# A change to a kernel

A Trainium2 kernel in raw Bass. Each change is traced through the code before it is run; then its result is given, and at the end why.

## The inputs

From the reference program:

~~~python
D_MODEL = 1024
BATCH = 1
SEQ = 1024
DEPTH = 1
GRID_W = 64
MEM_TOKENS = 256
MLSTM_HEADS = 4
MLSTM_QK_DIM = 64
MLSTM_V_DIM = 128
MLSTM_CHUNK = 64
MLSTM_CONV = 5
NA_HEADS = 8
NA_HEAD_DIM = 32
NA_WIN_ROWS = 8
NA_WIN_COLS = 16
MEM_HEADS = 4
MEM_HEAD_DIM = 64
N_BRANCH = 3
D_FF = 4 * D_MODEL
EPS = 1e-6
MLSTM_QK_W = MLSTM_HEADS * MLSTM_QK_DIM
MLSTM_V_W = MLSTM_HEADS * MLSTM_V_DIM
NA_W = NA_HEADS * NA_HEAD_DIM
MEM_W = MEM_HEADS * MEM_HEAD_DIM
IN_SPLITS = (2 * MLSTM_QK_W, MLSTM_V_W, MLSTM_V_W, 2 * MLSTM_HEADS, 2 * MLSTM_HEADS,
             3 * NA_W, MEM_W, N_BRANCH * D_MODEL)
D_IN = sum(IN_SPLITS)
A_DK = 128
A_DV = 128
A_HEADS = D_MODEL // (2 * A_DV)
CONV_K = 4
B_DK = 128
B_DV = 128
B_HEADS = D_MODEL // (2 * B_DV)
ROPE_BASE = 10000.0
CHUNK = 64
N_GROUPS = 8
EXPERTS_PER_GROUP = 8
N_EXPERTS = N_GROUPS * EXPERTS_PER_GROUP
TOP_K = 2
D_EXPERT = 256
A_QK = A_HEADS * A_DK
A_V = A_HEADS * A_DV
A_CONV = 2 * A_QK + A_V
B_QK = B_HEADS * B_DK
def setup_inputs(seed=0):
    out = dict(first_inputs(seed))
    for name, value in second_inputs(seed + 1).items():
        if name != "x":
            out[name + "_2"] = value
    return out
def setup_inputs(seed=0):
    import zlib
    import numpy as np
    out = dict(_drawn_inputs(seed))
    spreads = {}
    factors = {'conv_b': 4.02,
     'b_igate': 8.0,
     'g_na_q': 4.163,
     'g_na_k': 4.412,
     'rpb': 4.382,
     'g_mem': 4.277,
     'g_mem_q': 4.787,
     'g_mem_k': 6.107,
     'attn_norm_2': 3.197,
     'norm_a_2': 6.521,
     'norm_b_2': 8.0,
     'ffn_norm_2': 4.17,
     'final_norm_2': 2.868}
    for name, (base, spread) in spreads.items():
        noise = np.random.default_rng([zlib.crc32(name.encode()), seed]).standard_normal(out[name].shape)
        drawn = base * np.exp(spread * noise) if base else spread * noise
        out[name] = jnp.asarray(drawn.astype(out[name].dtype))
    for name, factor in factors.items():
        out[name] = (out[name] * factor).astype(out[name].dtype)
    return out
~~~

## The kernel

This version passes the check below. Parts that the changes do not touch are left out, as marked.

~~~python
import itertools
import math
from contextlib import ExitStack
import numpy as np
import concourse.bass as bass
from concourse import mybir
ALU = mybir.AluOpType
ACT = mybir.ActivationFunctionType
AX = mybir.AxisListType
F32 = mybir.dt.float32
I32 = mybir.dt.int32
U32 = mybir.dt.uint32
F32R = mybir.dt.float32r
P = 128
BANK = 512
D = 1024
S = 1024
KT = D // P
TT = S // P
MEM = 256
EPS = 1e-6
D_FF = 4096
# ... lines 23 to 29 left out
HALF = BANK // 2
class Steps:
    def __init__(self, nc, ctx, name):
        self.sem = ctx.enter_context(nc.semaphore(name))
        self.count = 0
# ... lines 35 to 44 left out
    def __init__(self, nc, ctx, io):
        self.nc, self.io, self.ctx = nc, io, ctx
        self.psum = ctx.enter_context(nc.psum_tensor("banks", [P, 8, BANK], F32))
        self.raw = ctx.enter_context(nc.sbuf_tensor("raw_weights", [P, KT, HALF], F32))
        self.raw_landed = ctx.enter_context(nc.semaphore("raw_weights_landed"))
        self.used = ctx.enter_context(nc.semaphore("weights_used"))
        self.chunks = weight_chunks(io)
        self.loaded = 0
        self.consts_landed = ctx.enter_context(nc.semaphore("consts_landed"))
        self.n_consts = 0
        self.k = {}
        self.upper_done = ctx.enter_context(nc.semaphore("weights_upper_parts_done"))
        self.split_done = ctx.enter_context(nc.semaphore("weights_split"))
    def bank(self, i, n=BANK, parts=P):
        return self.psum[0:parts, i, 0:n]
    def sb(self, mem, name, shape, dt=F32):
# ... lines 61 to 77 left out
    def parts(self, j):
        return [self.split_ring[:, (j + (j >= C_DOWN)) % RING, i, :, :] for i in range(2)]
# ... lines 80 to 91 left out
    def wait_split(self, pe, j):
        pe.wait_ge(self.split_done, j + 1)
def wide(ap):
    return ap.rearrange("p (a b) n -> p a (b n)", b=2)
def take_upper(engine, dst, src):
    return engine.tensor_copy(dst.bitcast(F32R), src)
def take_lower(engine, dst, whole, upper):
    return engine.tensor_tensor(dst.bitcast(F32R), whole, upper, ALU.subtract)
# ... lines 100 to 104 left out
C_QK, C_V, C_O, C_NAQK, C_NAV, C_MEMKV = range(0, 12, 2)
# ... lines 106 to 108 left out
C_FFN = C_OUT + 4
ORD = 2
C_DOWN = C_FFN + ORD
C_IN2 = C_DOWN + 16
# ... lines 113 to 139 left out
    eng.dma_start(c.k[name][tuple(slice(None) for _ in shape)], c.io["k_" + name]).then_inc(landed, 16)
# ... lines 141 to 156 left out
def first_norm(c, name, tiles, n_split, hT, needed, others, w_if):
    nc, n, upper = c.nc, len(tiles), hT[0]
    XS, XN, NB, SOON = 3, 2, 4, 4
    with ExitStack() as mem:
# ... lines 161 to 174 left out
        copied = c.sem(mem, name + "_copied")
# ... lines 176 to 178 left out
        V = Steps(nc, mem, name + "_dve_steps")
# ... lines 180 to 278 left out
def early_products(pe, c, hT, ch):
    w = c.parts(C_QK)
    for k in range(KT):
# ... lines 282 to 287 stand in the diff
        self.c, self.xn, self.gain = c, xn, gain
        self.ss, self.ms, self.rstd = (c.sb(mem, name + n, [P, TT]) for n in ("_ss", "_ms", "_rstd"))
        self.half = c.sb(mem, name + "_half", [P, 1])
        self.gain_there = c.sem(mem, name + "_gain_there")
        self.half_there = c.sem(mem, name + "_half_there")
        self.squared = c.sem(mem, name + "_squared")
        self.mean_there = c.sem(mem, name + "_mean_there")
        self.rstd_ready = c.sem(mem, name + "_rstd_ready")
        self.normed = c.sem(mem, name + "_normed")
        self.transposed = c.sem(mem, name + "_transposed")
        self.upper_taken = c.sem(mem, name + "_upper_taken")
        self.copied = c.sem(mem, name + "_copied")
# ... lines 300 to 306 left out
        self.c.nc.scalar.activation(self.row(i), x, ACT.Square, accum_out=self.ss[:, i:i + 1]).then_inc(self.squared, 1)
# ... lines 308 to 346 left out
def mm_tokens(pe, out, acts, m, w, kt=KT):
    for k in range(kt):
        last = pe.matmul(out, acts[:, k, m * P:(m + 1) * P], w[:, k, :], start=(k == 0), stop=(k == kt - 1))
    return last
def mm_channels(pe, out, acts, t0, nt, w, c0, kt=KT):
    for k in range(kt):
        last = pe.matmul(out, w[:, k, c0:c0 + P], acts[:, k, t0:t0 + nt], start=(k == 0), stop=(k == kt - 1))
    return last
PASSES = ((0, 0), (0, 1), (1, 0))
def split_tokens(pe, bank, acts, pair, w, kt=KT):
    for a in range(2):
        m = 2 * pair + a
        for k in range(kt):
            for x, y in PASSES:
                last = pe.matmul(bank[:, a * HALF:(a + 1) * HALF], acts[x][:, k, m * P:(m + 1) * P].bitcast(F32R),
                                 w[y][:, k, :].bitcast(F32R), start=(k == 0 and x == y), stop=(k == kt - 1 and x == 1))
    return last
# ... lines 364 to 369 left out
def split_channels(pe, out, acts, t0, nt, w, c0, kt=KT):
    for k in range(kt):
        for x, y in PASSES:
            last = pe.matmul(out, w[x][:, k, c0:c0 + P].bitcast(F32R), acts[y][:, k, t0:t0 + nt].bitcast(F32R),
                             start=(k == 0 and x == y), stop=(k == kt - 1 and x == 1))
    return last
# ... lines 376 to 378 left out
    PAD = M_CONV // 2
    with ExitStack() as mem:
        whole_back = c.sem(mem, "in1_whole_back")
        product = c.sem(mem, "in1_product")
        copied = c.sem(mem, "in1_copied")
# ... lines 384 to 395 left out
        I, X, T1, DCUM, A, M, W, WS = range(8)
# ... lines 397 to 528 left out
    PAD = M_CONV // 2
    V1 = M_V + 1
    N = 2 * TT
# ... lines 532 to 547 left out
        weights = part(4, M_HEADS, P)
# ... lines 549 to 579 left out
        I, X, T1, DCUM, A, M, W, WS = range(8)
# ... lines 581 to 637 left out
                        last = nc.tensor.transpose(c.bank(6 + p % 2)[:, (2 * a + i) * P:(2 * a + i + 1) * P], qkT[:, 2 + i, chunk(j)], c.k["ident"][:, :])
# ... lines 639 to 643 left out
                    last = nc.tensor.transpose(c.bank(m - DONE)[:, h * P:(h + 1) * P], h_of(t, h), c.k["ident"][:, :])
# ... lines 645 to 647 left out
                    nc.tensor.transpose(c.bank(4)[:, which * 64 + m * 8:which * 64 + m * 8 + 8], row(r)[:, chunk(m)], c.k["ident"][0:8, 0:8])
# ... lines 649 to 795 left out
            def finish(n):
                d, j = unit(n)
                dve.wait_ge(out_there, n + 1)
                den = c.psum[:, out_bank(n):out_bank(n) + 2, M_V:M_V + V1 + 1:V1]
                r = r_den[:, n % 2, :].rearrange("p (b i) -> p b i", b=2)
                floor = em_col[:, j, 4 * d:4 * d + 4].rearrange("p (i b) -> p b i", b=2)
                s_dve.then_wait(dve, nc.vector.scalar_tensor_tensor(r, den, -1.0, floor, ALU.mult, ALU.max))
                s_dve.then_wait(dve, nc.vector.tensor_tensor(r, den, r, ALU.max))
                last = nc.vector.reciprocal(r_den[:, n % 2, :], r_den[:, n % 2, :])
                if n < DONE:
                    last.then_inc(r_ready, 1)
                    return
                s_dve.then_wait(dve, last)
                dve.wait_ge(first_taken, N - n)
                for h in range(M_HEADS):
                    last = nc.vector.scalar_tensor_tensor(h_of(j, h), num(n, h), r_den[:, n % 2, place(h):place(h) + 1], h_of(j, h), ALU.mult, ALU.add)
                last.then_inc(second_taken, 1)
# ... lines 813 to 837 left out
def attention_inputs(c, whole, hT, memT, naT, v_na, qmT, kmT, v_mem):
    nc = c.nc
    units = [(C_NAQK, m, 512, NA_HD, naT, 0) for m in range(TT)]
    units += [(C_NAV, m, 256, MEM_HD, qmT, 4) for m in range(TT)]
# ... lines 842 to 848 stand in the diff
        sq = c.sb(mem, "at_squares", [P, NS, BANK])
# ... lines 850 to 854 left out
        V = Steps(nc, mem, "at_dve_steps")
# ... lines 856 to 859 left out
        product = c.sem(mem, "at_product")
# ... lines 861 to 865 left out
        turned_copied = c.sem(mem, "at_turned_copied")
# ... lines 867 to 872 left out
        def _(pe):
# ... lines 874 to 882 left out
            waiting = []
            for first in range(0, n, RUN):
                run = range(first, min(first + RUN, n))
                for r in range(2):
                    for i in run:
# ... lines 888 to 890 left out
                        if r == 0 and i >= NB:
                            pe.wait_ge(taken, i - NB + 1)
                        if r == 0 and j == C_NAQK:
                            pe.wait_ge(h_split, m + 1)
                        if r == 0 and j == C_MEMKV:
                            pe.wait_ge(mem_split, 1)
                        last = split_rows(nc.tensor, c.bank(i % NB), mem_parts if j == C_MEMKV else hT, m, c.wide_parts(j + r), r)
# ... lines 898 to 907 stand in the diff
            for i in waiting:
                turn(i)
        @block.scalar
        def _(act):
            for m in range(TT):
                cols = slice(m * P, (m + 1) * P)
                nc.scalar.activation(hT[0][:, :, cols].bitcast(F32R), whole[:, :, cols], ACT.Copy).then_inc(h_upper, 1)
# ... lines 915 to 921 stand in the diff
                b = c.bank(i % NB)
                part = b[:, 0:w] if j != C_NAV else b[:, 256:512]
                nc.scalar.activation(raw[:, i % NR, 0:w], part, ACT.Copy)
                if j == C_NAV:
# ... lines 926 to 987 left out
    units = []
# ... lines 989 to 995 left out
    for kind, _, hp in units:
# ... lines 997 to 1016 left out
        copied = c.sem(mem, "at_p_copied")
# ... lines 1018 to 1067 left out
                        last = nc.tensor.transpose(c.bank(4 + i % NT)[:, k * P:(k + 1) * P], p, c.k["ident"][:, :])
# ... lines 1069 to 1177 left out
def gated_branches(c, hT, h_plain, branches, acts_upper, lowers, sums, sums_plain, yT, gate_rows):
    nc = c.nc
    TILES = [w.shape[0] // P for _, w in branches]
    N = D // HALF
    UNITS_AB = [(0,), (1, 2)]
    QUARTER = [(ch, th) for ch in range(2) for th in range(2)]
    ORDER = [(n, u, b, ch, th) for n in range(N) for u in range(2) for b in UNITS_AB[u] for ch, th in QUARTER]
    with ExitStack() as mem:
# ... lines 1186 to 1192 stand in the diff
        ring = [half_tile(h_plain, i) for i in range(6)]
# ... lines 1194 to 1199 stand in the diff
        pw_there = [c.sem(mem, f"br_proj_there_{i}") for i in range(2)]
        pw_upper_done = c.sem(mem, "br_proj_upper_done")
        pw_split = c.sem(mem, "br_proj_split")
# ... lines 1203 to 1207 left out
        added = c.sem(mem, "br_added")
# ... lines 1209 to 1215 left out
        def _(sp):
            def load_pw(v):
                n, u = divmod(v, 2)
# ... lines 1219 to 1228 stand in the diff
                    sp.wait_ge(multiplied, i - len(ring) + 1)
                tile = (b * N + n) * 2 + ch
# ... lines 1231 to 1245 stand in the diff
                    load_gate(i + len(ring))
                if i % 12 == 3 and i // 12 + 1 < N:
                    load_pw(2 * (i // 12) + 2)
                if i % 12 == 11 and i // 12 + 1 < N:
# ... lines 1250 to 1274 left out
        def _(act):
# ... lines 1276 to 1283 left out
            act.wait_ge(gates.product, 7 * W)
# ... lines 1285 to 1287 left out
        def _(dve):
            def lower_act(b, k):
                dve.wait_ge(acts_upper_done, first_act[b] + k + 1)
# ... lines 1291 to 1307 stand in the diff
            split_pw(1)
            for b in (1, 2):
                for k in range(TILES[b]):
                    lower_act(b, k)
            n_added = 0
            for i, (n, u, b, ch, th) in enumerate(ORDER):
# ... lines 1314 to 1320 left out
                if b:
                    dve.wait_ge(multiplied, i + 1)
                    if b == 2:
                        dve.wait_ge(added, n_added - 3)
                    nc.vector.tensor_tensor(y, y, prod[i % 2], ALU.add).then_inc(added, 1)
# ... lines 1326 to 1328 left out
                if i % 12 == 9 and n + 1 < N:
# ... lines 1330 to 1336 stand in the diff
        xn = c.sb(mem, name + "_xn", [P, TileNorm.SLOTS, D])
        gain_row = c.sb(mem, name + "_gain", [P, D])
        norm = TileNorm(c, mem, name, xn, gain_row[:, :])
        product = c.sem(mem, name + "_product")
        added = c.sem(mem, name + "_added")
        x_there = c.sem(mem, name + "_x_there")
        V = Steps(nc, mem, name + "_dve_steps")
# ... lines 1344 to 1378 left out
        def _(pe):
# ... lines 1380 to 1392 left out
            for n in range(2):
                for r in range(2):
                    j = j0 + 2 * n + r
                    c.wait_split(pe, j)
                    for m in range(TT):
# ... lines 1398 to 1404 left out
                        if n and r and m >= LAG:
                            i = m - LAG
                            if i < 2:
                                pe.wait_ge(added, TT + 2 * i + 2)
                            norm.turn(pe, i)
                        if n and r and m >= LAG + 2:
# ... lines 1411 to 1419 stand in the diff
        def _(act):
            def keep_logits(h):
                act.wait_ge(logits_there, h + 1)
                nc.scalar.activation(logits[:, 4 * h:4 * h + 4, :], c.bank(4 + h)[:, 0:4 * GR].rearrange("p (t n) -> p t n", n=GR), ACT.Copy)
# ... lines 1424 to 1445 left out
        def _(dve):
# ... lines 1447 to 1463 left out
            for m in range(TT + LAG + 1):
# ... lines 1465 to 1472 left out
                if 1 <= m <= TT:
                    i = m - 1
                    norm.scale(dve, i, x_sb[:, i, :])
                    if keep is not None:
                        dve.wait_ge(norm.normed, i + 1)
                        if i >= 2:
                            dve.wait_ge(kept_stored[i % 2], 16 * (i // 2))
                        nc.vector.tensor_copy(kt[:, i % 2, :].rearrange("t (k p) -> t p k", k=KT),
                                              norm.row(i).rearrange("t (p k) -> t p k", k=KT)).then_inc(kept, 1)
# ... lines 1482 to 1490 stand in the diff
                                                  for t in range(2) for k in range(2))
        s1, s2, s3, s4 = sums
        self.acts = (self.a11, self.a12, s4, self.a22, s1, s2, s3)
        spare = [h_plain[i][:, k, BANK:S] for i in range(2) for k in range(4)]
# ... lines 1495 to 1498 left out
        self.raw = [[c.raw[:, 4 * k:4 * k + 4, i * P:(i + 1) * P] for i in range(2)] for k in range(2)]
        self.quarter = c.sem(mem, name + "_quarter_product")
        self.product = c.sem(mem, name + "_half_size_product")
        self.summed = c.sem(mem, name + "_weights_summed")
        self.operand_upper = c.sem(mem, name + "_operand_upper")
        self.made = c.sem(mem, name + "_operand_made")
# ... lines 1505 to 1509 left out
        self.first_copied = c.sem(mem, name + "_first_product_copied")
        self.evicted = c.sem(mem, name + "_evicted")
# ... lines 1512 to 1526 left out
    def wait_stored(self, eng, blocks):
# ... lines 1528 to 1530 left out
        else:
            for i in range(4):
                eng.wait_ge(self.stored[i], 16 * (blocks - ORD + (self.N_ORD // 2 if i < 2 else 0)))
    def rows(self, n):
        if n < self.N_ORD:
            ch, th = n // 2, n % 2
        else:
            w, q = (n - self.N_ORD) // 4, (n - self.N_ORD) % 4
# ... lines 1539 to 1545 stand in the diff
        return [t if w == 0 and len(t.shape) == 3 else t.rearrange("p (k n) -> p k n", k=4)
                for t in (self.late_temps if w else self.first_temps)]
    def whole(self, w, i):
        t1, t2, t3 = self.temps(w)
        (b11, _), (b21, b22) = self.raw
        return (b11, t2, b21, t3, t1, t2, b22)[i]
    def wait_slot(self, eng, w, i):
# ... lines 1553 to 1556 left out
    def load_half(self, sp, w, k):
# ... lines 1558 to 1561 left out
        src = self.weights(ORD + w)[k * BANK:(k + 1) * BANK, :].rearrange("(k p) n -> p k n", p=P)
# ... lines 1563 to 1566 left out
    def transfers(self, sp, after_first, after_block):
        sp.wait_ge(self.c.split_done, self.j0 + ORD)
        self.load_half(sp, 0, 0)
        self.load_half(sp, 0, 1)
        for n in range(self.N_ORD - 2):
            self.store(sp, n)
        self.load_half(sp, 1, 0)
        for n in range(self.N_ORD - 2, self.N_ORD):
            self.store(sp, n)
        self.load_half(sp, 1, 1)
        for w in range(self.W):
            n = self.N_ORD + 4 * w
            self.store(sp, n)
            if after_first is not None:
                after_first(w)
            if w + 2 < self.W:
                self.load_half(sp, w + 2, 0)
            self.store(sp, n + 1)
            self.store(sp, n + 2)
            if w + 2 < self.W:
                self.load_half(sp, w + 2, 1)
            if after_block is not None:
                after_block(w)
            self.store(sp, n + 3)
    def products(self, pe):
        c = self.c
        for i in range(self.N_ORD):
# ... lines 1594 to 1600 stand in the diff
                if w == 0 and i in (1, 3, 4, 6):
                    pe.wait_ge(self.s_ready, (1, 3, 4, 6).index(i) + 1)
                before, there = divmod(7 * w + i - 8, 7)
                if before < 0:
                    pe.wait_ge(self.ready, 7 * w + i + 1)
                elif there:
                    pe.wait_ge(self.evicted, 7 * before + self.EVICTED[there])
# ... lines 1608 to 1615 left out
    def finish(self, act, n, src=None):
        src = self.tile(n) if src is None else src
        for f in self.functions[:-1]:
            self.act_steps.then_wait(act, act.activation(self.tile(n), src, f))
            src = self.tile(n)
        act.activation(self.tile(n), src, self.functions[-1]).then_inc(self.ready, 1)
# ... lines 1622 to 1624 left out
        elif i in (2, 6):
# ... lines 1626 to 1630 left out
    def uppers_and_results(self, act, after_step):
        def sum_upper(i, s):
            act.wait_ge(self.s_whole, i + 1)
            act.activation(self.sums[s][0].bitcast(F32R), self.plain[s][1], ACT.Copy).then_inc(self.s_upper, 1)
        for n in range(self.N_ORD):
            self.wait_tile_free(act, n)
# ... lines 1637 to 1643 stand in the diff
                for i in range(4):
# ... lines 1645 to 1647 left out
        act.wait_ge(self.made, 7)
# ... lines 1649 to 1666 left out
    def sums_and_lowers(self, dve, after_step):
        V, W = self.V, self.W
# ... lines 1669 to 1714 left out
        (_, s1), (_, s2), (s3h, s3), (_, s4) = self.plain
# ... lines 1716 to 1741 left out
def ffn(c, hT, h_plain, x_sb, x_parts, uT, u_plain, gain, x_in, x_in_stored, x_rows, u_rows):
    nc = c.nc
    LAG = 3
    scratch = u_plain[0]
    with ExitStack() as mem:
        relu_tiles = c.sb(mem, "ff_relu", [P, 2, BANK])
        norm = TileNorm(c, mem, "ff", scratch[:, 0:TileNorm.SLOTS, :], scratch[:, TileNorm.SLOTS, :])
        def places(u, x):
            flat = x.rearrange("p t n -> p (t n)").rearrange("p (s k n) -> p s k n", s=4, k=4)
# ... lines 1751 to 1757 stand in the diff
        u_split = c.sem(mem, "ff_hidden_split")
        x_there = c.sem(mem, "ff_x_there")
        added = c.sem(mem, "ff_added")
        x_stored = c.sem(mem, "ff_x_stored")
        V = Steps(nc, mem, "ff_dve_steps")
        block = mem.enter_context(nc.Block())
        QUARTERS = D_FF // D
        LAST = 16 * QUARTERS - TT
# ... lines 1766 to 1768 left out
        def _(sp):
            def after_block(w):
                if w == W - 2:
                    sp.wait_ge(up.made, 7 * W)
                    c.load_chunks(sp, C_DOWN + 1)
# ... lines 1774 to 1790 left out
        def _(pe):
            up.products(nc.tensor)
            for f in range(QUARTERS):
                for n in range(2):
                    for h in range(2):
                        j = C_DOWN + 4 * f + 2 * n + h
                        c.wait_split(pe, j)
                        if n == 0:
# ... lines 1799 to 1806 stand in the diff
                            if h:
                                last.then_inc(product, 1)
                            if f == QUARTERS - 1 and n and h and m >= LAG:
                                i = m - LAG
                                if i < 2:
                                    pe.wait_ge(added, LAST + 2 * i + 2)
# ... lines 1813 to 1820 stand in the diff
                src = u_rows[(KT * f + k) * P:(KT * f + k + 1) * P, :]
                act.dma_start(u_plain[1][:, k, :], src).then_inc(u_there[k], 16)
            def after_step(w, i):
                if w == W - 7 and i == 6:
                    up.wait_stored(act, ORD)
# ... lines 1826 to 1893 left out
def delta_inputs(c, hT, qkv, gate, small, ss, conv):
    nc = c.nc
    PAD = A_CONV_K - 1
    NCH = 12
    with ExitStack() as mem:
        raw = c.sb(mem, "di_raw", [P, 2, PAD + S])
# ... lines 1900 to 1902 left out
        w_ba = [c.sb(mem, "di_w_ba_" + n, [P, KT, 8])[:, :, :] for n in ("upper", "lower")]
        small_T = c.sb(mem, "di_beta_alpha_rows", [8, S])
        product = c.sem(mem, "di_product")
        copied = c.sem(mem, "di_copied")
# ... lines 1907 to 1910 left out
        turned_copied = c.sem(mem, "di_turned_copied")
# ... lines 1912 to 1914 left out
        NB = 4
# ... lines 1916 to 1920 left out
        def _(pe):
            def turn(ch):
                pe.wait_ge(silu_done, ch + 1)
                for g in range(2):
                    b = 2 * ch + g
# ... lines 1926 to 1932 stand in the diff
            for ch in range(NCH):
                if ch % 2 == 0:
                    c.wait_split(pe, C_IN2 + ch // 2)
# ... lines 1936 to 1942 stand in the diff
            for m in range(TT):
# ... lines 1944 to 1950 stand in the diff
            pe.wait_ge(wba_split, 1)
            for th in range(2):
# ... lines 1953 to 1966 stand in the diff
            act.wait_ge(zeroed, 1)
            def squares(ch):
                for g in range(2):
                    b = 2 * ch + g
                    act.wait_ge(turned_copied, b + 1)
# ... lines 1972 to 1976 left out
            def silu(ch):
                act.wait_ge(conv_done, ch + 1)
                nc.scalar.activation(cv[ch % 2], cv[ch % 2], ACT.Silu).then_inc(silu_done, 1)
            for ch in range(NCH):
                for th in range(2):
                    g = 2 * ch + th
                    act.wait_ge(product, g + 1)
                    if g % 4 == 3:
# ... lines 1985 to 1991 stand in the diff
                    squares(ch - 2)
            silu(NCH - 1)
            for m in range(TT):
                g = 2 * NCH + m
                act.wait_ge(product, g + 1)
# ... lines 1997 to 2010 stand in the diff
            def copy(ch):
                for g in range(2):
# ... lines 2013 to 2019 stand in the diff
                if ch == 0:
                    wait_consts(c, dve)
                    split(dve, nc.vector, tap, c.k["w_ba"][:, :, :], w_ba[0], w_ba[1]).then_inc(wba_split, 1)
                dve.wait_ge(copied, 2 * ch + 2)
# ... lines 2024 to 2026 left out
                for i in range(A_CONV_K):
                    src = raw[:, ch % 2, i:i + S].rearrange("p (a b) -> p a b", a=2)
# ... lines 2029 to 2054 left out
HB = 64
# ... lines 2056 to 2058 left out
def delta_rule(c, qkv, o, small, ss, scratch, ring):
    nc = c.nc
    H, C = A_HEADS, TT
    with ExitStack() as mem:
# ... lines 2063 to 2068 left out
        M = ring[:, 0:LEVELS * 256].rearrange("p (l n) -> p l n", l=LEVELS)
        AT, F_0, F_1 = (ring[:, 1536 + i * BANK:1536 + (i + 1) * BANK] for i in range(3))
        T, U, X = (ring[:, 3072 + i * 256:3072 + (i + 1) * 256] for i in range(3))
# ... lines 2072 to 2083 left out
        V = Steps(nc, mem, "dr_dve_steps")
        A = Steps(nc, mem, "dr_act_steps")
# ... lines 2086 to 2118 left out
                        last = nc.tensor.transpose(head(c.bank(i % 2), h), head(src, h), c.k["ident"][:, :])
# ... lines 2120 to 2311 left out
            def finish(m):
                dve.wait_ge(s["ors"], m + 1)
                for h in range(H):
                    ins = nc.vector.scalar_tensor_tensor(head(o[:, m, :], h), head(c.bank(1), h), ors[:, m, h:h + 1], head(o[:, m, :], h),
                                                         ALU.mult, ALU.mult)
                ins.then_inc(s["o_done"], 1)
# ... lines 2318 to 2427 left out
        product = c.sem(mem, "ri_product")
# ... lines 2429 to 2548 left out
                        last = nc.tensor.transpose(head(c.bank(i), h), head(src[:, m, :], h), c.k["ident"][:, :])
# ... lines 2550 to 2554 left out
                    last = nc.tensor.transpose(head(c.bank(3), h), head(first[:, m, :], h), c.k["ident"][:, :])
# ... lines 2556 to 2561 left out
                    last = nc.tensor.transpose(head(c.bank(7), h), head(o[:, m, :], h), c.k["ident"][:, :])
# ... lines 2563 to 2619 left out
            def finish(m):
                dve.wait_ge(s["ors"], m + 1)
                for h in range(H):
                    ins = nc.vector.scalar_tensor_tensor(head(o[:, m, :], h), head(c.bank(4 + m % 2), h), ors[:, m, h:h + 1],
                                                         head(o[:, m, :], h), ALU.mult, ALU.mult)
                ins.then_inc(s["o_done"], 1)
# ... lines 2626 to 2659 left out
    units, at = [], 0
# ... lines 2661 to 2665 left out
LAST = len(UNITS) - 1
# ... lines 2667 to 2673 left out
    def __init__(self, c, mem, places):
        self.c = c
        self.first_landed = [c.sem(mem, f"expert_gate_up_landed_{i}") for i in range(SLOTS)]
        self.down_landed = [c.sem(mem, f"expert_down_landed_{i}") for i in range(SLOTS)]
        self.gate, self.up, self.down = [], [], []
        for p in places:
            self.add_place(p)
        self.xg = c.sb(mem, "ex_x", [P, 2, D])
        self.table = c.sb(mem, "ex_table", [1, COUNT_AT + 1], I32)
# ... lines 2683 to 2689 left out
        io = self.c.io
# ... lines 2691 to 2694 left out
        src = self.c.io["w_down_2"][bass.ds(expert, 1), :, :].rearrange("e (k p) n -> p (e k) n", p=P)
# ... lines 2696 to 2787 left out
            nc.tensor.matmul(c.bank(6)[0:1, E:E + P], ovexp[:, :], c.k["ident"][:, :], start=True, stop=True).then_inc(ovrow_there, 1)
# ... lines 2789 to 2913 left out
        hT = c.sb(mem, "ex_hT", [P, HT, P])
# ... lines 2915 to 3027 left out
                    last = nc.tensor.transpose(c.bank(k // 4)[:, k % 4 * P:(k % 4 + 1) * P], xg[:, q, k * P:(k + 1) * P], c.k["ident"][:, :])
# ... lines 3029 to 3046 left out
                    last = nc.tensor.transpose(c.bank(3)[:, f * P:(f + 1) * P], h[:, f * P:(f + 1) * P], c.k["ident"][:, :])
# ... lines 3048 to 3147 left out
    def __init__(self, c, mem, x_sb, y_rows, pairs, junk, weights, out):
        self.c, self.x_sb, self.y_rows, self.pairs, self.junk, self.weights, self.out = c, x_sb, y_rows, pairs, junk, weights, out
        self.diag = c.sb(mem, "co_diagonals", [P, max(len(self.ON_PE), 1), 2, P])
        self.ss = c.sb(mem, "co_ss", [P, TT])
        self.rstd = c.sb(mem, "co_rstd", [P, TT])
        self.half = c.sb(mem, "co_half", [P, 1])
        self.steps = Steps(c.nc, mem, "co_pool_steps")
        self.rows_there = [c.sem(mem, f"co_rows_there_{i}") for i in range(TT)]
        self.diag_ready = c.sem(mem, "co_diagonals_ready")
        self.weighed = c.sem(mem, "co_weighed")
        self.half_added = c.sem(mem, "co_half_added")
        self.summed = c.sem(mem, "co_summed")
        self.squared = c.sem(mem, "co_squared")
        self.rstd_ready = c.sem(mem, "co_rstd_ready")
        self.normed = c.sem(mem, "co_normed")
        self.stored = c.sem(mem, "co_stored")
# ... lines 3164 to 3178 left out
                self.c.nc.vector.tensor_scalar(self.diag[:, e, k, :], self.c.k["ident"][:, :], self.weights[:, k, m:m + 1], None,
                                               ALU.mult).then_inc(self.diag_ready, 1)
# ... lines 3181 to 3240 left out
def build(nc, io, out):
    with ExitStack() as ctx:
# ... lines 3243 to 3246 left out
        x_lower, x_sb = c.same_place(ctx, ("branches_lower", "x"), [P, TT, D])
# ... lines 3248 to 3252 left out
        upper_0, hT, lower, hT_2 = c.same_place(ctx, ("hT_upper_0", "hT", "hT_lower", "hT_2"), [P, KT, S])
        x1_dram = nc.dram_tensor("x1_rows", (S, D), F32, kind="Internal").ap()
        x1_stored = c.sem(ctx, "x1_stored")
        work = ctx.enter_context(ExitStack())
        ring, dr_ring, c.split_ring = c.same_place(work, ("na_bias_tables", "dr_scratch", "split_weights"), [P, RING, 2, KT, HALF])
        with ExitStack() as b1:
            with ExitStack() as ml:
# ... lines 3260 to 3277 left out
                m_dram = nc.dram_tensor("ml_m_rows", (2, TT, M_HEADS, P), F32, kind="Internal").ap()
                w_dram = nc.dram_tensor("ml_w_rows", (2, TT, 2, 2, P), F32, kind="Internal").ap()
# ... lines 3280 to 3306 left out
            with ExitStack() as br:
# ... lines 3308 to 3311 left out
                def sums(first, second):
                    return [[p[:, i:i + 2, :].rearrange("p a (b n) -> p (a b) n", n=BANK) for i in (at, at + 2)]
                            for p in (first, second) for at in (0, 4)]
                gate_dram = nc.dram_tensor("gate_rows", (3 * D, S), F32, kind="Internal").ap()
                gated_branches(c, h_parts, [h_plain, hT], [(hmT, io["w_proj_mlstm"]), (hnT, io["w_proj_na"]), (hcT, io["w_proj_mem"])],
                               [s_34[:, 0:4, :], s_34[:, 4:6, :], s_34[:, 6:8, :]],
                               [flat_lower[:, 0:4, :], flat_lower[:, 4:6, :], flat_lower[:, 6:8, :]],
# ... lines 3319 to 3325 stand in the diff
            u_whole, u_lower = c.same_place(ff, ("uT_whole", "uT_lower"), [P, KT, S])
            u_dram = nc.dram_tensor("u_rows", (D_FF, S), F32, kind="Internal").ap()
            ffn(c, h_parts, [h_plain, hT], x_sb, x_lower, [u_upper, u_lower], [u_plain, u_whole], io["k_attn_norm_row"],
# ... lines 3329 to 3335 left out
        y_rows = nc.dram_tensor("y_rows", (2 * S, D), F32, kind="Internal").ap()
        o_a, o_b = x_sb[:, :, 0:BANK], x_sb[:, :, BANK:D]
        with ExitStack() as dr:
            qkv = c.sb(dr, "qkv_a", [P, TT, 3 * BANK])
            small = c.sb(dr, "beta_alpha", [P, TT, 8])
# ... lines 3341 to 3351 left out
        logits = c.raw[:, :, :].rearrange("p k n -> p (k n)")[:, 0:TT * GR].rearrange("p (t n) -> p t n", n=GR)
# ... lines 3353 to 3486 left out
~~~

## The check

Each version is built for the chip and then run in the instruction-level simulator with its race detector on. The run must end, and the outputs must be finite and agree with the reference within bounds. A version can fail by a data race, a semaphore race, a deadlock, NaN or inf, wrong values, a read of memory that it has not written, or a refusal by the build. The simulator fills memory that was never written with NaN and refuses most reads of bytes that still belong to an earlier tile.

## Change 1, to the kernel above

~~~diff
--- before.py
+++ after.py
@@ -282,6 +282,13 @@
         for x, y in PASSES:
             yield pe.matmul(c.bank(2 + ch), w[x][:, k, ch * P:(ch + 1) * P].bitcast(F32R), hT[y][:, k, 0:BANK].bitcast(F32R),
                             start=(k == 0 and x == y), stop=(k == KT - 1 and x == 1))
+def next_products(pe, c, hT, j, out):
+    w = c.parts(j)
+    for k in range(KT):
+        for x, y in PASSES:
+            yield pe.matmul(out, w[x][:, k, 0:P].bitcast(F32R), hT[y][:, k, 0:BANK].bitcast(F32R),
+                            start=(k == 0 and x == y), stop=(k == KT - 1 and x == 1))
+AHEAD_BANK = 4
 class TileNorm:
     SLOTS = 3
     def __init__(self, c, mem, name, xn, gain):
@@ -842,7 +849,7 @@
     units += [(C_MEMKV, m, 256, MEM_HD, kmT, 6) for m in range(MEM // P)]
     n = len(units)
     RUN = 4
-    NEXT_SPLIT = {5: C_NAV, 8: C_NAV + 1, 13: C_MEMKV, 16: C_MEMKV + 1}
+    NEXT_SPLIT = {4: C_NAV, 8: C_NAV + 1, 12: C_MEMKV, 14: C_MEMKV + 1}
     NB, NR, NS, G = 6, 4, 3, 512 // NA_HD
     with ExitStack() as mem:
         raw = c.sb(mem, "at_raw", [P, NR, BANK])
@@ -898,10 +905,10 @@
                         if r:
                             last.then_inc(product, 1)
                             waiting.append(i)
-                            if len(waiting) > 3:
+                            if len(waiting) > RUN or run[-1] + 1 == n:
                                 turn(waiting.pop(0))
                             continue
-                        if i + 1 == n or (i == run[-1] and units[i + 1][0] != j):
+                        if i + 1 < n and i == run[-1] and units[i + 1][0] != j:
                             last.then_inc(c.used, 1)
                         if waiting:
                             turn(waiting.pop(0))
@@ -915,7 +922,9 @@
             nc.scalar.activation(mem_parts[0].bitcast(F32R), memT, ACT.Copy).then_inc(h_upper, 1)
             for i, (j, m, w, *_) in enumerate(units):
                 act.wait_ge(product, i + 1)
-                if i + 1 == n or units[i + 1][0] != j:
+                if i + 1 == n:
+                    act.sem_inc(c.used, 2)
+                elif units[i + 1][0] != j:
                     act.sem_inc(c.used, 1)
                 if i >= NR:
                     act.wait_ge(turned, i - NR + 1)
@@ -1186,7 +1195,7 @@
         pair = c.sb(mem, "br_gate_pair", [P, 2, BANK])
         gates = SevenProducts(c, mem, "br", hT, h_plain, sums, sums_plain, pair, C_BRANCH,
                               lambda b: c.io["w_in"][:, IN1["branch"] + b * HALF:IN1["branch"] + (b + 1) * HALF],
-                              3 * N, gate_rows, (ACT.Sigmoid,))
+                              3 * N, gate_rows, (ACT.Sigmoid,), 0, False)
         W = gates.W
         def half_tile(parts, i):
             return parts[i // 4][:, i % 4, 0:BANK]
@@ -1194,6 +1203,11 @@
         prod = [half_tile(h_plain, i) for i in (6, 7)]
         def pw(parts, v):
             return parts[:, 4 + v % 2 * 2:6 + v % 2 * 2, 0:BANK].rearrange("p a (b n) -> p a b n", b=2)
+        raw = c.raw[:, :, :].rearrange("p k n -> p (k n)")
+        def pw_whole(v):
+            if v < 2:
+                return raw[:, v * D:(v + 1) * D].rearrange("p (a b n) -> p a b n", a=2, b=2)
+            return pw(h_plain[1], v)
         def pw_tile(parts, v, k):
             return parts[:, 4 + v % 2 * 2 + k // 2, k % 2 * HALF:(k % 2 + 1) * HALF]
         first_act = [0, TILES[0], TILES[0] + TILES[1]]
@@ -1219,10 +1233,10 @@
                 if v >= 2:
                     sp.wait_ge(proj_there, 12 * ((v - 2) // 2) + (4, 12)[v % 2])
                 else:
-                    sp.wait_ge(gates.product, 7 * (W - 1) + 3)
+                    sp.wait_ge(gates.made, 7 * W)
                 for a in range(2):
                     src = proj_of(a + 1, n) if u else proj_of(0, n)[2 * a * P:2 * (a + 1) * P, :]
-                    sp.dma_start(pw(h_plain[1], v)[:, a, :, :], src.rearrange("(b p) n -> p b n", p=P)).then_inc(pw_there[v % 2], 16)
+                    sp.dma_start(pw_whole(v)[:, a, :, :], src.rearrange("(b p) n -> p b n", p=P)).then_inc(pw_there[v % 2], 16)
             def load_gate(i):
                 n, u, b, ch, th = ORDER[i]
                 if i >= len(ring):
@@ -1231,15 +1245,18 @@
                 sp.dma_start(ring[i % len(ring)], gate_rows[tile * P:(tile + 1) * P, th * BANK:(th + 1) * BANK]).then_inc(gate_there[i % len(ring)], 16)
             def after_first(w):
                 if w == W - 1:
-                    for v in range(2):
-                        load_pw(v)
+                    sp.wait_ge(gates.product, 7 * w + 3)
                     gates.wait_stored(sp, 5)
                     for i in range(len(ring)):
                         load_gate(i)
             c.load_chunks(sp, C_BRANCH + ORD)
-            gates.transfers(sp, after_first, None)
+            def after_block(w):
+                if w == W - 2:
+                    for v in range(2):
+                        load_pw(v)
+            gates.transfers(sp, after_first, after_block)
             gates.wait_stored(sp, 3 * N)
-            sp.wait_ge(gates.made, 7 * W)
+            sp.wait_ge(pw_split, 2)
             c.load_chunks(sp, C_OUT + 1)
             for i in range(len(ORDER)):
                 if i + len(ring) < len(ORDER):
@@ -1291,17 +1308,17 @@
                 take_lower(nc.vector, lowers[b][:, k, :], branches[b][0][:, k, :], acts_upper[b][:, k, :]).then_inc(acts_split, 1)
             def split_pw(v):
                 dve.wait_ge(pw_there[v % 2], 32 * (v // 2 + 1))
-                take_upper(nc.vector, pw(hT[0], v), pw(h_plain[1], v)).then_inc(pw_upper_done, 1)
+                take_upper(nc.vector, pw(hT[0], v), pw_whole(v)).then_inc(pw_upper_done, 1)
                 dve.wait_ge(pw_upper_done, v + 1)
-                take_lower(nc.vector, pw(hT[1], v), pw(h_plain[1], v), pw(hT[0], v)).then_inc(pw_split, 1)
+                take_lower(nc.vector, pw(hT[1], v), pw_whole(v), pw(hT[0], v)).then_inc(pw_split, 1)
             def after_step(w, i):
                 if w < W - 1:
                     return
-                if i == 3:
+                if i == 2:
                     split_pw(0)
-                if i in (4, 5):
-                    lower_act(0, 2 * (i - 4))
-                    lower_act(0, 2 * (i - 4) + 1)
+                if i in (3, 4):
+                    lower_act(0, 2 * (i - 3))
+                    lower_act(0, 2 * (i - 3) + 1)
             c.split_chunk(dve, C_BRANCH)
             c.split_chunk(dve, C_BRANCH + 1)
             gates.sums_and_lowers(nc.vector, after_step)
@@ -1330,7 +1347,7 @@
                     split_pw(2 * n + 2)
                 if i == 11:
                     c.split_chunk(dve, C_OUT)
-def project_norm(c, name, acts, j0, x_sb, residual, gain, whole=None, hT=None, keep=None, logits=None, x_out=None):
+def project_norm(c, name, acts, j0, x_sb, residual, gain, whole=None, hT=None, keep=None, logits=None, x_out=None, ahead=None):
     nc = c.nc
     LAG = 3
     with ExitStack() as mem:
@@ -1411,9 +1428,17 @@
                             route(m - LAG - 2)
                     if r == 0:
                         last.then_inc(c.used, 1)
+            soon = None if ahead is None else next_products(nc.tensor, c, acts, ahead, c.bank(AHEAD_BANK))
             for i in range(TT - LAG, TT):
                 norm.turn(pe, i)
                 route(i - 2)
+                if soon is not None:
+                    if i == TT - LAG:
+                        pe.wait_ge(added, TT + AHEAD_BANK + 1)
+                        pe.wait_ge(norm.copied, TT)
+                        c.wait_split(pe, ahead)
+                    for _ in itertools.islice(soon, KT):
+                        pass
             route(TT - 2)
             route(TT - 1)
         @block.scalar
@@ -1482,9 +1507,10 @@
 class SevenProducts:
     ORDER = (0, 5, 1, 6, 4, 3, 2)
     EVICTED = (None, 1, 2, 3, 5, 6, 7)
-    def __init__(self, c, mem, name, hT, h_plain, sums, sums_plain, pair, j0, weights, blocks, rows, functions):
+    def __init__(self, c, mem, name, hT, h_plain, sums, sums_plain, pair, j0, weights, blocks, rows, functions, first_bank, first_done):
         self.c, self.hT, self.j0, self.weights, self.rows_out, self.functions = c, hT, j0, weights, rows, functions
         self.W = blocks - ORD
+        self.first_bank, self.first_done = first_bank, first_done
         self.N_ORD = 4 * ORD
         self.sums, self.plain = sums, sums_plain
         self.a11, self.a12, self.a21, self.a22 = ([p[:, 4 * k:4 * k + 4, t * BANK:(t + 1) * BANK] for p in hT]
@@ -1539,7 +1565,16 @@
             ch, th = 2 * (ORD + w) + (0, 1, 0, 1)[q], (0, 1, 1, 0)[q]
         return self.rows_out[ch * P:(ch + 1) * P, th * BANK:(th + 1) * BANK]
     def bank(self, w, i):
-        return self.c.bank((7 * w + i) % 8)
+        return self.c.bank((7 * w + i + self.first_bank) % 8)
+    def quarter_bank(self, i):
+        return self.c.bank((i + self.first_bank) % 8)
+    def wait_bank(self, eng, bank):
+        end = 7 * self.W
+        w, i = divmod(end - 8 + (bank - self.first_bank - end) % 8, 7)
+        if i:
+            eng.wait_ge(self.evicted, 7 * w + self.EVICTED[i])
+        else:
+            eng.wait_ge(self.first_copied, w + 1)
     def operand(self, w, i):
         return [self.ring[:, (7 * w + i) % 8, x, :, :] for x in range(2)]
     def temps(self, w):
@@ -1594,7 +1629,10 @@
             j = self.j0 + i // 4
             if i % 4 == 0:
                 c.wait_split(pe, j)
-            split_channels(pe, c.bank(i % 8), self.hT, (i % 2) * BANK, BANK, c.parts(j), (i // 2 % 2) * P).then_inc(self.quarter, 1)
+            if i == 0 and self.first_done:
+                continue
+            last = split_channels(pe, self.quarter_bank(i), self.hT, (i % 2) * BANK, BANK, c.parts(j), (i // 2 % 2) * P)
+            last.then_inc(self.quarter, 2 if i == 1 and self.first_done else 1)
         for w in range(self.W):
             for i in range(7):
                 pe.wait_ge(self.made, 7 * w + i + 1)
@@ -1637,7 +1675,7 @@
             act.wait_ge(self.quarter, n + 1)
             if n % 4 == 3:
                 act.sem_inc(self.c.used, 1)
-            self.finish(act, n, self.c.bank(n % 8))
+            self.finish(act, n, self.quarter_bank(n))
             if n in (2, 3, 4):
                 sum_upper(n - 2, (1, 2, 0)[n - 2])
             if n == 5:
@@ -1751,7 +1789,8 @@
             four = [[p[:, i:i + 2, :].rearrange("p a (b n) -> p (a b) n", n=BANK) for p in u] for i in (4, 6)]
             return four + [[flat[:, 0, :, :], flat[:, 1, :, :]], [flat[:, 2, :, :], flat[:, 3, :, :]]]
         up = SevenProducts(c, mem, "ff_up", hT, h_plain, places(uT, x_parts), places(u_plain, x_sb), relu_tiles, C_FFN,
-                           lambda b: c.io["w_up"][:, b * HALF:(b + 1) * HALF], D_FF // HALF, u_rows, (ACT.Relu, ACT.Square))
+                           lambda b: c.io["w_up"][:, b * HALF:(b + 1) * HALF], D_FF // HALF, u_rows, (ACT.Relu, ACT.Square),
+                           AHEAD_BANK, True)
         W = up.W
         product = c.sem(mem, "ff_product")
         u_there = [c.sem(mem, f"ff_hidden_there_{i}") for i in range(KT)]
@@ -1799,8 +1838,7 @@
                             pe.wait_ge(u_split, KT * f + 4 * (h + 1))
                         for m in range(TT):
                             if f + n + h == 0:
-                                if m < 2:
-                                    pe.wait_ge(up.evicted, 7 * W - 1 + m)
+                                up.wait_bank(pe, m)
                             elif h == 0:
                                 pe.wait_ge(added, 16 * f + 8 * (n - 1) + m + 1)
                             last = split_rows(nc.tensor, c.bank(m), uT, m, c.wide_parts(j), h)
@@ -1813,8 +1851,15 @@
                                 norm.turn(pe, i)
                         if h == 0:
                             last.then_inc(c.used, 1)
+            soon = next_products(nc.tensor, c, hT, C_IN2, c.bank(AHEAD_BANK))
             for i in range(TT - LAG, TT):
                 norm.turn(pe, i)
+                if i == TT - LAG:
+                    pe.wait_ge(added, LAST + AHEAD_BANK + 1)
+                    pe.wait_ge(norm.copied, TT)
+                    c.wait_split(pe, C_IN2)
+                for _ in itertools.islice(soon, KT):
+                    pass
         @block.scalar
         def _(act):
             def load_hidden(f, k):
@@ -1926,7 +1971,7 @@
                     if b >= 4:
                         pe.wait_ge(turned_copied, b - 3)
                     for k in range(4):
-                        last = nc.tensor.transpose(c.bank(NB + b % 4)[:, k * P:(k + 1) * P],
+                        last = nc.tensor.transpose(c.bank(b % 4)[:, k * P:(k + 1) * P],
                                                    cv[ch % 2][:, g, k * P:(k + 1) * P], c.k["ident"][:, :])
                     last.then_inc(turned, 1)
             g = 0
@@ -1936,7 +1981,9 @@
                 for th in range(2):
                     if g >= NB:
                         pe.wait_ge(copied, g - NB + 1)
-                    split_channels(nc.tensor, c.bank(g % NB), hT, th * BANK, BANK, c.parts(C_IN2 + ch // 2), ch % 2 * P).then_inc(product, 1)
+                    if g:
+                        last = split_channels(nc.tensor, c.bank(AHEAD_BANK + g % NB), hT, th * BANK, BANK, c.parts(C_IN2 + ch // 2), ch % 2 * P)
+                        last.then_inc(product, 2 if g == 1 else 1)
                     g += 1
                 if ch:
                     turn(ch - 1)
@@ -1944,7 +1991,7 @@
                 pe.wait_ge(copied, g - NB + 1)
                 if m % 4 == 0:
                     c.wait_split(pe, C_IN2 + 6 + m // 4)
-                split_tokens(nc.tensor, c.bank(g % NB), hT, m % 4, c.parts(C_IN2 + 6 + m // 4)).then_inc(product, 1)
+                split_tokens(nc.tensor, c.bank(AHEAD_BANK + g % NB), hT, m % 4, c.parts(C_IN2 + 6 + m // 4)).then_inc(product, 1)
                 g += 1
                 if m == 0:
                     turn(NCH - 1)
@@ -1953,14 +2000,14 @@
                 pe.wait_ge(copied, g - NB + 1)
                 for k in range(KT):
                     for x, y in PASSES:
-                        last = nc.tensor.matmul(c.bank(g % NB, parts=8), w_ba[x][:, k, :].bitcast(F32R),
+                        last = nc.tensor.matmul(c.bank(AHEAD_BANK + g % NB, parts=8), w_ba[x][:, k, :].bitcast(F32R),
                                                 hT[y][:, k, th * BANK:(th + 1) * BANK].bitcast(F32R),
                                                 start=(k == 0 and x == y), stop=(k == KT - 1 and x == 1))
                 last.then_inc(product, 1)
                 g += 1
             pe.wait_ge(copied, g)
             for m in range(TT):
-                last = nc.tensor.transpose(c.bank(g % NB)[:, m * 8:(m + 1) * 8], small_T[:, m * P:(m + 1) * P], c.k["ident"][0:8, 0:8])
+                last = nc.tensor.transpose(c.bank(AHEAD_BANK + g % NB)[:, m * 8:(m + 1) * 8], small_T[:, m * P:(m + 1) * P], c.k["ident"][0:8, 0:8])
             last.then_inc(product, 1)
         @block.scalar
         def _(act):
@@ -1985,7 +2032,7 @@
                         act.sem_inc(c.used, 1)
                     if ch >= 2 and th == 0:
                         act.wait_ge(conv_done, ch - 1)
-                    nc.scalar.activation(raw[:, ch % 2, PAD + th * BANK:PAD + (th + 1) * BANK], c.bank(g % NB), ACT.Copy).then_inc(copied, 1)
+                    nc.scalar.activation(raw[:, ch % 2, PAD + th * BANK:PAD + (th + 1) * BANK], c.bank(AHEAD_BANK + g % NB), ACT.Copy).then_inc(copied, 1)
                     if ch and th == 0:
                         silu(ch - 1)
                 if 2 <= ch < 10:
@@ -1997,14 +2044,14 @@
                 if m % 4 == 3:
                     act.sem_inc(c.used, 1)
                 nc.scalar.activation(gate[:, m % 4 * 2:m % 4 * 2 + 2, m // 4 * HALF:(m // 4 + 1) * HALF],
-                                     c.bank(g % NB).rearrange("p (t n) -> p t n", t=2), ACT.Silu).then_inc(copied, 1)
+                                     c.bank(AHEAD_BANK + g % NB).rearrange("p (t n) -> p t n", t=2), ACT.Silu).then_inc(copied, 1)
             g = 2 * NCH + TT
             for th in range(2):
                 act.wait_ge(product, g + 1)
-                nc.scalar.activation(small_T[:, th * BANK:(th + 1) * BANK], c.bank(g % NB, parts=8), ACT.Copy).then_inc(copied, 1)
+                nc.scalar.activation(small_T[:, th * BANK:(th + 1) * BANK], c.bank(AHEAD_BANK + g % NB, parts=8), ACT.Copy).then_inc(copied, 1)
                 g += 1
             act.wait_ge(product, g + 1)
-            nc.scalar.activation(small[:, :, :], c.bank(g % NB)[:, 0:8 * TT].rearrange("p (t n) -> p t n", n=8), ACT.Copy).then_inc(copied, 1)
+            nc.scalar.activation(small[:, :, :], c.bank(AHEAD_BANK + g % NB)[:, 0:8 * TT].rearrange("p (t n) -> p t n", n=8), ACT.Copy).then_inc(copied, 1)
         @block.vector
         def _(dve):
             nc.vector.memset(raw[:, :, 0:PAD], 0.0).then_inc(zeroed, 1)
@@ -2013,7 +2060,7 @@
                     b = 2 * ch + g
                     dve.wait_ge(turned, b + 1)
                     nc.vector.tensor_copy(qkv[:, 4 * g:4 * g + 4, ch * P:(ch + 1) * P],
-                                          c.bank(NB + b % 4).rearrange("p (a b) -> p a b", a=4)).then_inc(turned_copied, 1)
+                                          c.bank(b % 4).rearrange("p (a b) -> p a b", a=4)).then_inc(turned_copied, 1)
             for ch in range(NCH):
                 if ch % 2 == 0:
                     c.split_chunk(dve, C_IN2 + ch // 2 + 1)
@@ -3319,7 +3366,7 @@
                                sums(s_12, s_34), sums(yT, s_34_plain), yT, gate_dram)
                 sm.close()
                 project_norm(c, "out1", h_parts, C_OUT, x_sb, x_rows, io["k_g_ffn_row"], whole=yT,
-                             x_out=(x1_dram, x1_stored))
+                             x_out=(x1_dram, x1_stored), ahead=C_FFN)
         x2_dram = nc.dram_tensor("x2_rows", (S, D), F32, kind="Internal").ap()
         with ExitStack() as ff:
             u_plain, u_upper = c.same_place(ff, ("ff_scratch", "uT_upper"), [P, KT, S])
~~~

### Trace

1. Hunks in order.
 - `next_products` and `AHEAD_BANK = 4`: the first product of the next stage, 24 matmuls as a generator.
 - `attention_inputs`: `NEXT_SPLIT` keys, the `turn` rule, and who increments `c.used` for the MEMKV pair.
 - `gated_branches`: the first two projection weights load into `c.raw`; waits on `gates.made`, `gates.product` and `pw_split` move; DVE `after_step` work moves one step earlier.
 - `project_norm`: optional `ahead` product into bank 4.
 - `SevenProducts`: `first_bank`, `first_done`, `wait_bank`.
 - `ffn`: banks rotated by 4, per-bank waits, a product ahead for `C_IN2`.
 - `delta_inputs`: products move to banks 4..7, transposes to 0..3, g = 0 is skipped.
 - `build`: `ahead=C_FFN`.

2. Attention, PE. n = 18; the runs are 0-3, 4-7, 8-11, 12-15, 16-17. In run 0, r = 1, `waiting` grows to 4, and `> RUN` does not pop. Run 1, r = 0, pops `turn(0..3)` after units 4..7; r = 1 refills to 4. Unit 6 needs `taken` 1. Unit 15 needs `taken` 10, so ACT has reached unit 9, which needs `turned` 6; turns 0..10 are issued before it. The last run pops 12 and 13 in r = 0, 14 and 15 in r = 1, and the tail turns 16 and 17. Every unit is turned once, and ACT's `turned` wait is met at each trip.

3. Can the earlier splits lock? Suppose the tightest ring, two slots. At unit 4 the split of chunk 8 needs chunk 6 used, which PE signals at unit 7, r = 0; turns 0..2 before it need only DVE units 0..2. At 12, chunk 10 needs chunk 8, signalled at unit 15, r = 0, ahead of the pop of `turn(11)`. At 14, chunk 11 needs chunk 9, signalled by ACT after `product` 16; run 3, r = 1 pops nothing, and ACT reaches unit 15 with `turned` 11. No cycle.

4. `c.used`: PE adds for chunks 6 and 8, ACT for 7 and 9, then `act.sem_inc(c.used, 2)` after `product` 18. The total stays six. The old PE increment at unit 17, r = 0, was unordered with ACT's increment at unit 15; one engine now does both, which tightens the order.

5. Projection weights in `c.raw`. The flat view is 8 * 256 = 2048 elements; v = 0 takes 0:1024, v = 1 takes 1024:2048, each 2 x 2 x 256. The same bytes are `SevenProducts.raw`. The load waits `gates.made, 7 * W` = 70, when every operand is made. SP waits for this in `after_block(W - 2)`, before the last store of block 8. Could made 70 need that store? `ffn` already waits `up.made, 7 * W` at the same point and then loads chunks into `c.raw`, and block 8's results need only block 7's tiles. The place is live and the bytes are free.

6. The next writer of `c.raw` is `load_chunks(sp, C_OUT + 1)`, now behind `pw_split` 2. `take_lower` of v = 1 raises it to 2, and it follows both uppers through `pw_upper_done`. The wait on made is carried by the loads themselves.

7. `split_pw(0)` writes `hT[0][:, 4:6, 0:BANK]`, part of a12. With `ORDER = (0, 5, 1, ...)`, a12 is read by slot 2, so product 66 must be done. Formerly the load's wait on `7 * (W - 1) + 3` carried this. Does anything now? `after_step(9, 2)` follows DVE's step 2. `finish` with `src=None` applies ACT's function to a tile already holding a sum, and `EVICTED[2]` = 2 marks slot 2's bank as read there, which suggests that DVE's sum at step 2 waits for product 66. The line itself is left out; the printed structure fits the order.

8. The six gate tiles in `h_plain` keep their order: `sp.wait_ge(gates.product, 7 * w + 3)` moved to `after_first`.

9. `lower_act` moves to steps 3 and 4 and waits for `acts_upper_done`. ACT's `after_step` is left out and unaltered. If ACT took those uppers only after a result of DVE's step 4, this would lock; no printed line says so. The upper's place is s3, read by slot 3, which does not itself force a later step.

10. `project_norm` ahead. Bank 4 was last filled at n = 1, m = 4, and `added` 8 + 4 + 1 = 13 frees it. `turn(i)` for i < 2 waits for `TT + 2 * i + 2`, so it fills banks 2i and 2i + 1; turns stay in banks 0..3. `route` uses bank 4 only with logits, which `out1` does not have. LAG = 3 trips times 8 matmuls is 24 = KT * 3: the group closes exactly.

11. `norm.copied, TT` is waited for after `turn(5)`. With one increment per tile at most 6 could come, and this would hang. A turn fills two banks; with one increment per bank, 8 means tiles 0..3, exactly columns 0:512 that are read. The copying lines are left out, but the two-bank turn supports that count.

12. `wait_split(pe, ahead)`: `delta_inputs` begins by splitting `C_IN2 + 1`, so `C_IN2` is split before its block; `gated_branches` likewise splits `C_OUT` ahead. Whether `C_FFN` and `C_IN2` are split before the last norm tiles lies in lines left out.

13. `SevenProducts`: quarter 0 is t0 = 0, c0 = 0, the same slices as `next_products`. i = 1 adds 2, so `quarter` ends at 8. The first increment follows matmuls that, as the Trainium skill's TensorE page states, complete in program order, so bank 4 is ready. `bank` and `quarter_bank` shift alike, so the reuse distance of 8 holds.

14. `wait_bank` in `ffn`: W = 14, end = 98. Bank 0: p = 92, slot 1, evicted 92. Bank 3: p = 95, slot 4, 96. Bank 4: 97. Bank 5: 98. Bank 6: p = 90, block 12 slot 6, 91. Bank 7: p = 91, slot 0, `first_copied` 14. All are the last users and all are reachable.

15. `ffn` ahead: LAST = 56, and `added` 61 is m = 4 of the final pass. The interleaved transposes go to other banks; the PSUM page says a first matmul clears bits only in its own bank, so bank 4's sum survives.

16. `delta_inputs`: g = 0 is in bank 4, as made ahead; g = 1 adds 2 to `product`. PE, ACT and the small rows all use `AHEAD_BANK + g % NB`, at most bank 7; the transposes and DVE's copy both use `b % 4`. Each side moved.

17. Weighing: no printed line shows a fault. The riskiest access is the write of a12 by `split_pw(0)`, probably closed by the step-2 sum behind `EVICTED`; the riskiest wait is `norm.copied, TT`, closed if each bank counts one. A hang would be the likeliest failure, but the forecast is a pass.

Verdict before the run: it passes the check (chance of passing: 71 in 100).

### Result

The version passed the check. It also gave the right result on a Trainium2 chip.

## Why change 1 passed

A near version failed with a data race:

~~~text
RaceCondition: Single-core race (core 0)
READ(hT_upper) without proper synchronization with prior op WRITE(hT_spare) that updates br_gate_there_0 to 16, but this READ only waited on br_gate_there_0 >= 0. The prior op is SDMA packets on HWDGE queue of SP (qSPDynamicHW) engines 0,1,2,3,4,5,6,7,8,9,10,11,12,13,14,15 (#155 on engine 0).
Prior Instruction I-5825 :  SP DMACopy wait:S[br_result_stored_3]>=48 out=[dt.float32@hT_spare_set:[[8192, 128], [1, 512]]] in=[dt.float32@gate_rows_set:[[1024, 128], [1, 512]]] queue=qSPDynamicHW mode=Copy oob_is_err=True cce_op=AluOpType.bypass single_packet=False ant_dge_precooked=True  update:S[br_gate_there_0]+=16
[cut]
~~~

From that version to this one (the hunks that bear on the fault; 3 others are left out):

~~~diff
--- before.py
+++ after.py
@@ -1238,14 +1245,17 @@
                 sp.dma_start(ring[i % len(ring)], gate_rows[tile * P:(tile + 1) * P, th * BANK:(th + 1) * BANK]).then_inc(gate_there[i % len(ring)], 16)
             def after_first(w):
-                if w == W - 2:
-                    for v in range(2):
-                        load_pw(v)
+                if w == W - 1:
+                    sp.wait_ge(gates.product, 7 * w + 3)
                     gates.wait_stored(sp, 5)
                     for i in range(len(ring)):
                         load_gate(i)
             c.load_chunks(sp, C_BRANCH + ORD)
-            gates.transfers(sp, after_first, None)
+            def after_block(w):
+                if w == W - 2:
+                    for v in range(2):
+                        load_pw(v)
+            gates.transfers(sp, after_first, after_block)
             gates.wait_stored(sp, 3 * N)
-            sp.wait_ge(gates.made, 7 * W)
+            sp.wait_ge(pw_split, 2)
             c.load_chunks(sp, C_OUT + 1)
             for i in range(len(ORDER)):
~~~

The place that broke in the near version is the prefetch of gate tiles into `ring`, whose first four tiles are `h_plain[0][:, 0..3, 0:BANK]`. The message writes one of them, `hT_spare`, and reads `hT_upper`, so the two names share bytes. The quarter `a11`, `p[:, 0:4, 0:BANK]`, likely lies in those bytes.

The near version issued the six loads in `after_first` at `if w == W - 2:`. What `load_pw` waits for ahead of them in the near version is not printed, but the race shows that it does not cover this read. Their own wait was `gates.wait_stored(sp, 5)`, which for `stored[3]` is 16 * (5 - 2) = 48, the printed `br_result_stored_3>=48`. That count of stored results says nothing of PE having finished with the activations in block 9. W is 10, so block 9 still had to read them. The message does not name the reader in the printed part; likely a product of a later block.

The passing version loads at `if w == W - 1:` behind `sp.wait_ge(gates.product, 7 * w + 3)`, which is 66. `ORDER` begins 0, 5, 1 and `acts` begins a11, a12, so after three products of block 9 both quarters are dead.

The kernel before the change had the same count inside `load_pw`, ahead of the gate loads. The rule comes from code and message: a DMA that reuses operand bytes must wait, directly or through a chain of waits, for a count that follows the last read.

The trace in hindsight. The forecast was right. Step 8 decided it, naming `sp.wait_ge(gates.product, 7 * w + 3)`, but it said only that the order is kept. It did not state that `ring` overlaps the upper activations, so the risk was closed thinly; step 17 ranked other places higher. Step 7 supplied the count, product 66.



Steps 5, 7, 9, 11 and 12 rest on left-out lines, and the banks of `turn` in steps 10 and 15 are inferred from printed waits. The pass settles, for the simulator, that steps 5, 9, 11 and 12 hide no hang and that step 7 hides no race; the chip run gave the right result as well.

To carry over. When a prefetch into a place shared with matmul operands is moved, check that it still waits for the product count after the last read; a wait on stored results of earlier blocks does not cover those reads.
